# A change to a kernel

A Trainium2 kernel in Tile. Each change is traced through the code before it is run; then its result is given, and at the end why.

## The inputs

From the reference program:

~~~python
D_MODEL = 2048
BATCH = 1
SEQ = 256
DEPTH = 2
N_MIXERS = 2
GLA_HEADS = 4
GLA_DK = D_MODEL // 2
GLA_DV = D_MODEL
GLA_DK_HEAD = GLA_DK // GLA_HEADS
GLA_DV_HEAD = GLA_DV // GLA_HEADS
GLA_RANK = 16
GLA_TAU = 16.0
GLA_CHUNK = 64
FOX_HEADS = 16
FOX_HEAD_DIM = D_MODEL // FOX_HEADS
FOX_Q_BLOCK = 128
D_FF = 5632
CONV_WIDTH = 3
NORM_EPS = 1e-6
MOD_SCALE = 0.1
kernel_name = "hybrid_gla_fox_convffn_adaln"
_drawn_inputs = setup_inputs
def setup_inputs(seed: int = 0) -> dict:
    key = jax.random.key(seed)
    ks = jax.random.split(key, 24)
    n_gla = (DEPTH + 1) // 2
    n_fox = DEPTH // 2
    f32 = jnp.float32
    def w(k, shape, fan_in, scale=1.0):
        return (scale * fan_in ** -0.5) * jax.random.normal(k, shape, f32)
    def gain(k, shape):
        return 1.0 + 0.05 * jax.random.normal(k, shape, f32)
    gla_in = 2 * GLA_DK + 2 * GLA_DV + GLA_RANK
    fox_in = 4 * D_MODEL + FOX_HEADS
    return {
        "x": jax.random.normal(ks[0], (BATCH, SEQ, D_MODEL), f32),
        "c": jax.random.normal(ks[1], (BATCH, D_MODEL), f32),
        "w_mod": w(ks[2], (DEPTH, D_MODEL, 6 * D_MODEL), D_MODEL, MOD_SCALE),
        "b_mod": 0.02 * jax.random.normal(ks[3], (DEPTH, 6 * D_MODEL), f32),
        "norm_mix": gain(ks[4], (DEPTH, D_MODEL)),
        "norm_ffn": gain(ks[5], (DEPTH, D_MODEL)),
        "gla_w_in": w(ks[6], (n_gla, D_MODEL, gla_in), D_MODEL),
        "gla_w_gate": w(ks[7], (n_gla, GLA_RANK, GLA_DK), GLA_RANK),
        "gla_b_gate": 0.1 * jax.random.normal(ks[8], (n_gla, GLA_DK), f32),
        "gla_norm": gain(ks[9], (n_gla, GLA_DV)),
        "gla_w_out": w(ks[10], (n_gla, GLA_DV, D_MODEL), GLA_DV),
        "fox_w_in": w(ks[11], (n_fox, D_MODEL, fox_in), D_MODEL),
        "fox_b_f": 3.0 + 0.5 * jax.random.normal(ks[12], (n_fox, FOX_HEADS), f32),
        "fox_q_norm": gain(ks[13], (n_fox, FOX_HEAD_DIM)),
        "fox_k_norm": gain(ks[14], (n_fox, FOX_HEAD_DIM)),
        "fox_w_out": w(ks[15], (n_fox, D_MODEL, D_MODEL), D_MODEL),
        "ffn_w_up": w(ks[16], (DEPTH, D_MODEL, 2 * D_FF), D_MODEL),
        "ffn_conv_w": w(ks[17], (DEPTH, CONV_WIDTH, 2 * D_FF), CONV_WIDTH),
        "ffn_conv_b": 0.02 * jax.random.normal(ks[18], (DEPTH, 2 * D_FF), f32),
        "ffn_w_down": w(ks[19], (DEPTH, D_FF, D_MODEL), D_FF),
        "norm_final": gain(ks[20], (D_MODEL,)),
    }
def setup_inputs(seed=0):
    import zlib
    import numpy as np
    out = dict(_drawn_inputs(seed))
    spreads = {}
    factors = {'fox_q_norm': 8.0, 'fox_k_norm': 8.0, 'ffn_conv_b': 3.043}
    for name, (base, spread) in spreads.items():
        noise = np.random.default_rng([zlib.crc32(name.encode()), seed]).standard_normal(out[name].shape)
        drawn = base * np.exp(spread * noise) if base else spread * noise
        out[name] = __import__('jax').numpy.asarray(drawn.astype(out[name].dtype))
    for name, factor in factors.items():
        out[name] = (out[name] * factor).astype(out[name].dtype)
    return out
~~~

## The kernel

This version passes the check below.

~~~python
from collections import deque
from contextlib import ExitStack
import concourse.bass as bass
import concourse.tile as tile
from concourse import mybir
from concourse.masks import make_identity
from concourse._compat import with_exitstack
F32 = mybir.dt.float32
F32R = mybir.dt.float32r
I32 = mybir.dt.int32
AF = mybir.ActivationFunctionType
ALU = mybir.AluOpType
AX = mybir.AxisListType
PSUM = bass.MemoryType.PSUM
P = 128
D = 2048
T = 256
TT = T // P
KT = D // P
DFF = 5632
FT = DFF // P
EPS = 1e-6
RANK = 16
CH = 64
GH = 4
FH = 16
SECT = {"sh_m": 0, "sc_m": 1, "g_m": 2, "sh_f": 3, "sc_f": 4, "g_f": 5}
RING = 4
NBIG = 13
@with_exitstack
def kernel_body(
    ctx: ExitStack,
    tc: tile.TileContext,
    x, c, w_mod, b_mod, norm_mix, norm_ffn,
    gla_w_in, gla_w_gate, gla_b_gate, gla_norm, gla_w_out,
    fox_w_in, fox_b_f, fox_q_norm, fox_k_norm, fox_w_out,
    ffn_w_up, ffn_conv_w, ffn_conv_b, ffn_w_down, norm_final,
    out,
):
    nc = tc.nc
    ctx.enter_context(nc.allow_non_contiguous_dma(reason="small strided loads")) if hasattr(nc, "allow_non_contiguous_dma") else None
    const = ctx.enter_context(tc.tile_pool(name="const", bufs=1))
    ring = ctx.enter_context(tc.tile_pool(name="ring", bufs=RING))
    big = ctx.enter_context(tc.tile_pool(name="big", bufs=NBIG))
    accp = ctx.enter_context(tc.tile_pool(name="accp", bufs=1))
    tmp = ctx.enter_context(tc.tile_pool(name="tmp", bufs=2))
    psA = ctx.enter_context(tc.tile_pool(name="psA", bufs=6, space=PSUM))
    psM = ctx.enter_context(tc.tile_pool(name="psM", bufs=2, space=PSUM))
    cnt = [0]
    def nm(s):
        cnt[0] += 1
        return f"{s}_{cnt[0]}"
    def bigt(shape, s="big"):
        return big.tile(shape, F32, tag="s8", name=nm(s))
    def ringt(shape, s="w"):
        return ring.tile(shape, F32, tag="w", name=nm(s))
    def t2(s="t2"):
        return tmp.tile([P, 512], F32, tag="t2", bufs=4, name=nm(s))
    def t23(s="t2"):
        return t2(s).rearrange("p (j t) -> p j t", j=2)
    def t1(s="t1"):
        return tmp.tile([P, T], F32, tag="t1", bufs=5, name=nm(s))
    def split(src, s, shape, bufs=2):
        n_ = src.shape[-1]
        hi = tmp.tile(shape, F32R, tag=s + "h", bufs=bufs, name=nm(s + "h"))[:, :n_]
        lo = tmp.tile(shape, F32R, tag=s + "l", bufs=bufs, name=nm(s + "l"))[:, :n_]
        nc.scalar.copy(out=hi, in_=src)
        nc.vector.tensor_tensor(out=lo, in0=src, in1=hi.bitcast(F32), op=ALU.subtract)
        return hi, lo
    def misc():
        return psM.tile([P, 512], F32, tag="m", name=nm("pm"))
    ident = const.tile([P, P], F32, name="ident")
    make_identity(nc, ident)
    ones = const.tile([P, P], F32, name="ones")
    nc.vector.memset(ones, 1.0)
    one = ones[:, 0:1]
    tri = const.tile([P, P], F32, name="tri")
    nc.gpsimd.affine_select(out=tri, in_=ones, pattern=[[1, P]], compare_op=ALU.is_ge,
                            fill=0.0, base=0, channel_multiplier=-1)
    mgla = const.tile([P, P], F32, name="mgla")
    nc.vector.tensor_scalar_mul(mgla, tri, 1.0 / 16.0)
    nc.vector.memset(mgla[0:CH, CH:P], 0.0)
    rows = ringt([P, P], "rows")
    r0 = {}
    n = 0
    for key, src, cnt_r in (
        ("c", c.rearrange("b (r p) -> (b r) p", p=P), KT),
        ("nmix", norm_mix.rearrange("l (r p) -> (l r) p", p=P), 2 * KT),
        ("nffn", norm_ffn.rearrange("l (r p) -> (l r) p", p=P), 2 * KT),
        ("nfin", norm_final.rearrange("(r p) -> r p", p=P), KT),
        ("gnorm", gla_norm.rearrange("l (r p) -> (l r) p", p=P), KT),
        ("qn", fox_q_norm, 1),
        ("kn", fox_k_norm, 1),
    ):
        nc.sync.dma_start(out=rows[n:n + cnt_r, :], in_=src)
        r0[key] = n
        n += cnt_r
    nrows = n
    pv = misc()
    nc.tensor.transpose(pv[:, :nrows], rows[:nrows, :], ident[:nrows, :nrows])
    vec = const.tile([P, P], F32, name="vec")
    nc.vector.tensor_copy(out=vec[:, :nrows], in_=pv[:, :nrows])
    cT = const.tile([P, KT], F32, name="cT")
    cth = const.tile([P, KT], F32, name="cth")
    craw = vec[:, r0["c"]:r0["c"] + KT]
    nc.scalar.activation(cth, craw, AF.Tanh, scale=0.5)
    nc.vector.scalar_tensor_tensor(out=cth, in0=cth, scalar=1.0, in1=craw, op0=ALU.add, op1=ALU.mult)
    nc.vector.tensor_scalar_mul(cT, cth, 0.5)
    nc.vector.tensor_scalar_mul(vec[:, r0["gnorm"]:r0["gnorm"] + KT], vec[:, r0["gnorm"]:r0["gnorm"] + KT], 0.5)
    gn05 = vec[:, r0["gnorm"]:r0["gnorm"] + KT]
    nc.vector.tensor_scalar_mul(vec[:, r0["qn"]:r0["qn"] + 1], vec[:, r0["qn"]:r0["qn"] + 1], float(P) ** -0.5)
    qgain = vec[:, r0["qn"]:r0["qn"] + 1]
    kgain = vec[:, r0["kn"]:r0["kn"] + 1]
    nfin = vec[:, r0["nfin"]:r0["nfin"] + KT]
    bm = const.tile([P, 192], F32, name="bm")
    def load_bmod():
        for hh in range(2):
            br = ringt([P, P], "brow")
            nc.sync.dma_start(out=br[:96, :], in_=b_mod[hh].rearrange("(r p) -> r p", p=P))
            pb = misc()
            nc.tensor.transpose(pb[:, :96], br[:96, :], ident[:96, :96])
            nc.vector.tensor_copy(out=bm[:, hh * 96:(hh + 1) * 96], in_=pb[:, :96])
    R88 = 2 * FT
    cw = const.tile([P, 8, R88], F32, name="cw")
    def load_conv():
        cr = ringt([P, 8, P], "crow")
        nc.sync.dma_start(out=cr[:R88, 0:6, :], in_=ffn_conv_w.rearrange("l t (r p) -> r (l t) p", p=P))
        nc.sync.dma_start(out=cr[:R88, 6:8, :], in_=ffn_conv_b.rearrange("l (r p) -> r l p", p=P))
        for j0 in (0, 4):
            pc = misc()
            for j in range(4):
                nc.tensor.transpose(pc[:, j * R88:(j + 1) * R88], cr[:R88, j0 + j, :], ident[:R88, :R88])
            nc.vector.tensor_copy(out=cw[:, j0:j0 + 4, :], in_=pc[:, :4 * R88].rearrange("p (j r) -> p j r", j=4))
    bfc = const.tile([FH, 1], F32, name="bfc")
    mod = const.tile([P, 12, KT], F32, name="mod")
    bg = deque()
    def mod_tasks(l, key):
        s = SECT[key]
        st = {}
        def chunk(kt):
            def f():
                wt = ringt([P, D], "wm")
                nc.sync.dma_start(out=wt, in_=w_mod[l, kt * P:(kt + 1) * P, s * D:(s + 1) * D])
                if kt == 0:
                    st["a"] = accp.tile([P, D], F32, tag="acc", name=nm("acc"))
                    nc.vector.tensor_scalar(out=st["a"], in0=wt, scalar1=cT[:, 0:1], scalar2=None, op0=ALU.mult)
                else:
                    nc.vector.scalar_tensor_tensor(out=st["a"], in0=wt, scalar=cT[:, kt:kt + 1], in1=st["a"],
                                                   op0=ALU.mult, op1=ALU.add)
                if kt == KT - 1:
                    pm = misc()
                    for m in range(KT):
                        nc.tensor.matmul(pm[:, m:m + 1], st["a"][:, m * P:(m + 1) * P], one, start=True, stop=True)
                    dst = mod[:, l * 6 + s, :]
                    b0 = l * 96 + s * KT
                    nc.vector.tensor_tensor(out=dst, in0=pm[:, :KT], in1=bm[:, b0:b0 + KT], op=ALU.add)
                    if key[:2] == "sc":
                        gsrc = r0["nmix" if key == "sc_m" else "nffn"] + l * KT
                        nc.vector.scalar_tensor_tensor(out=dst, in0=dst, scalar=1.0, in1=vec[:, gsrc:gsrc + KT],
                                                       op0=ALU.add, op1=ALU.mult)
                    elif key[0] == "g":
                        nc.vector.tensor_scalar_add(dst, dst, 1.0)
            return f
        for kt in range(KT):
            bg.append(chunk(kt))
    def modcol(l, key, m):
        return mod[:, l * 6 + SECT[key], m:m + 1]
    side = deque()
    pace = {"bg": 0.0, "acc": 0.0, "side": 0.0, "sacc": 0.0}
    def tick():
        pace["acc"] += pace["bg"]
        while pace["acc"] >= 1.0 and bg:
            pace["acc"] -= 1.0
            bg.popleft()()
        pace["sacc"] += pace["side"]
        while pace["sacc"] >= 1.0 and side:
            pace["sacc"] -= 1.0
            side.popleft()()
    def drain_bg():
        while bg:
            bg.popleft()()
    def set_pace(nchunks):
        pace["bg"] = len(bg) / float(nchunks)
        pace["acc"] = 0.0
    def rsqrt(dst, src, scale, nn):
        v = tmp.tile([P, 16], F32, tag="rs_v", name=nm("rv"))
        t = tmp.tile([P, 16], F32, tag="rs_t", name=nm("rt"))
        v, t = v[:, :nn], t[:, :nn]
        nc.vector.tensor_scalar(out=v, in0=src, scalar1=scale, scalar2=EPS, op0=ALU.mult, op1=ALU.add)
        q = dst
        nc.vector.tensor_scalar(out=q.bitcast(I32), in0=v.bitcast(I32), scalar1=1, scalar2=None,
                                op0=ALU.logical_shift_right)
        nc.vector.tensor_scalar(out=q.bitcast(I32), in0=q.bitcast(I32), scalar1=-1.0,
                                scalar2=float(0x5F3759DF), op0=ALU.mult, op1=ALU.add)
        for _ in range(3):
            nc.vector.tensor_tensor(out=t, in0=v, in1=q, op=ALU.mult)
            nc.vector.tensor_tensor(out=t, in0=t, in1=q, op=ALU.mult)
            nc.vector.tensor_scalar(out=t, in0=t, scalar1=-0.5, scalar2=1.5, op0=ALU.mult, op1=ALU.add)
            nc.vector.tensor_tensor(out=q, in0=t, in1=q, op=ALU.mult)
    def bcast_cols(cols):
        pb = misc()
        for i, col in enumerate(cols):
            dg = tmp.tile([P, P], F32, tag="dg", name=nm("dg"))
            nc.vector.tensor_scalar(out=dg, in0=ident, scalar1=col, scalar2=None, op0=ALU.mult)
            nc.tensor.matmul(pb[:, i * P:(i + 1) * P], ones, dg, start=True, stop=True)
        return pb
    xT = const.tile([P, KT, T], F32, name="xT")
    def load_x():
        xs = []
        for tt in range(TT):
            xt = bigt([P, D], "xtok")
            nc.sync.dma_start(out=xt, in_=x[0, tt * P:(tt + 1) * P, :])
            xs.append(xt)
        for m in range(0, KT, 2):
            px = misc()
            for j in range(2):
                for tt in range(TT):
                    nc.tensor.transpose(px[:, j * T + tt * P:j * T + (tt + 1) * P],
                                        xs[tt][:, (m + j) * P:(m + j + 1) * P], ident)
            nc.scalar.copy(out=xT[:, m:m + 2, :], in_=px.rearrange("p (j t) -> p j t", j=2))
            stat(m)
    ss = {}
    def stat(m):
        sq = t23("sq") if m else None
        if m == 0:
            ss["t"] = tmp.tile([P, 2, T], F32, tag="ss", bufs=1, name=nm("ss"))
            nc.scalar.activation(ss["t"], xT[:, 0:2, :], AF.Square)
        else:
            nc.scalar.activation(sq, xT[:, m:m + 2, :], AF.Square)
            nc.vector.tensor_tensor(out=ss["t"], in0=ss["t"], in1=sq, op=ALU.add)
    def token_rstd():
        pq = misc()
        for tt in range(TT):
            for j in range(2):
                nc.tensor.matmul(pq[:, tt:tt + 1], ss["t"][:, j, tt * P:(tt + 1) * P], one,
                                 start=(j == 0), stop=(j == 1))
        rs = tmp.tile([P, 2], F32, tag="rs", name=nm("rs"))
        rsqrt(rs, pq[:, :2], 1.0 / D, 2)
        return rs
    def make_h(l, kind):
        rs = token_rstd()
        pb = bcast_cols([rs[:, 0:1], rs[:, 1:2]])
        hh = [big.tile([P, 8, T], F32R, tag="s8", name=nm("hh")) for _ in range(2)]
        hl = [big.tile([P, 8, T], F32R, tag="s8", name=nm("hl")) for _ in range(2)]
        for m in range(KT):
            t = t1("hn")
            sc, sh = modcol(l, "sc_" + kind, m), modcol(l, "sh_" + kind, m)
            hi, lo = hh[m // 8][:, m % 8, :], hl[m // 8][:, m % 8, :]
            nc.vector.tensor_tensor(out=t, in0=xT[:, m, :], in1=pb[:, :T], op=ALU.mult)
            nc.scalar.activation(hi, t, AF.Identity, scale=sc, bias=sh)
            nc.vector.tensor_scalar(out=t, in0=t, scalar1=sc, scalar2=sh, op0=ALU.mult, op1=ALU.add)
            nc.vector.tensor_tensor(out=lo, in0=t, in1=hi.bitcast(F32), op=ALU.subtract)
        return lambda kt: (hh[kt // 8][:, kt % 8, :], hl[kt // 8][:, kt % 8, :])
    def raw_operand(tiles):
        return lambda kt: split(tiles[kt // 8][:, kt % 8, :], "o", [P, T], 3)
    def load_chunk(w, kt, cols):
        wt = ringt([P, 2, 1024])
        o = 0
        for c0, cn in cols:
            nc.sync.dma_start(out=wt[:, :, o:o + cn],
                              in_=w[kt * P:(kt + 2) * P, c0:c0 + cn].rearrange("(k p) m -> p k m", p=P))
            o += cn
        return wt
    def stream_a(w, nk, cols, rhs):
        ps = [psA.tile([P, 2, T], F32, tag="a", name=nm("pa")) for _ in range(4)]
        for kt in range(0, nk, 2):
            wt = load_chunk(w, kt, cols)
            for kk in range(2):
                k = kt + kk
                rh, rl = rhs(k)
                wh, wl = split(wt[:, kk, :], "w", [P, 1024])
                for m in range(8):
                    ms = slice(m * P, (m + 1) * P)
                    o = ps[m // 2][:, m % 2, :]
                    nc.tensor.matmul(o, wh[:, ms], rh, start=(k == 0 and m % 2 == 0), stop=False,
                                     skip_group_check=True)
                    nc.tensor.matmul(o, wh[:, ms], rl, start=False, stop=False, skip_group_check=True)
                    nc.tensor.matmul(o, wl[:, ms], rh, start=False, stop=(k == nk - 1), skip_group_check=True)
            tick()
        return ps
    def stream_b(w, nk, c0, lhs):
        ps = [psA.tile([P, 512], F32, tag="a", name=nm("pb")) for _ in range(4)]
        for kt in range(0, nk, 2):
            wt = load_chunk(w, kt, [(c0, 1024)])
            for kk in range(2):
                k = kt + kk
                lh, ll = lhs(k)
                wh, wl = split(wt[:, kk, :], "w", [P, 1024])
                for tt in range(TT):
                    ts_ = slice(tt * P, (tt + 1) * P)
                    for hf in range(2):
                        hs_ = slice(hf * 512, (hf + 1) * 512)
                        o = ps[tt * 2 + hf]
                        nc.tensor.matmul(o, lh[:, ts_], wh[:, hs_], start=(k == 0), stop=False)
                        nc.tensor.matmul(o, ll[:, ts_], wh[:, hs_], start=False, stop=False)
                        nc.tensor.matmul(o, lh[:, ts_], wl[:, hs_], start=False, stop=(k == nk - 1))
            tick()
        return ps
    def load_narrow(src):
        wn = ringt([P, D], "wn")[:, :KT * 16 + 112]
        nc.vector.memset(wn[:, KT * 16:], 0.0)
        nc.sync.dma_start(out=wn[:, :KT * 16].rearrange("p (k r) -> p k r", r=16),
                          in_=src.rearrange("(k p) r -> p k r", p=P))
        return wn
    def narrow(wn, lhs):
        pa = misc()
        nh, nl = split(wn, "w", [P, 1024])
        for k in range(KT):
            lh, ll = lhs(k)
            cs = slice(k * 16, k * 16 + P)
            nc.tensor.matmul(pa[:, :T], nh[:, cs], lh, start=(k == 0), stop=False)
            nc.tensor.matmul(pa[:, :T], nh[:, cs], ll, start=False, stop=False)
            nc.tensor.matmul(pa[:, :T], nl[:, cs], lh, start=False, stop=(k == KT - 1))
        return pa
    def residual(l, key, ps, m0, last=None):
        for m in range(8):
            nc.vector.scalar_tensor_tensor(out=xT[:, m0 + m, :], in0=ps[m // 2][:, m % 2, :],
                                           scalar=modcol(l, key, m0 + m), in1=xT[:, m0 + m, :],
                                           op0=ALU.mult, op1=ALU.add)
            if m % 2 == 1:
                stat(m0 + m - 1)
    def project_out(l, w, rhs, key):
        for g in range(2):
            ps = stream_a(w, KT, [(g * 1024, 1024)], rhs)
            residual(l, key, ps, g * 8)
    def v_token_major(w, c0, lhs):
        vt = [bigt([P, D], "v") for _ in range(TT)]
        for g in range(2):
            ps = stream_b(w, KT, c0 + g * 1024, lhs)
            for tt in range(TT):
                for hf in range(2):
                    dst = vt[tt][:, g * 1024 + hf * 512:g * 1024 + (hf + 1) * 512]
                    if hf == 0:
                        nc.vector.tensor_copy(out=dst, in_=ps[tt * 2 + hf])
                    else:
                        nc.scalar.copy(out=dst, in_=ps[tt * 2 + hf])
        return vt
    def log_sigmoid(dst, z, e, bias=None):
        nc.scalar.activation(e, z, AF.Abs)
        nc.scalar.activation(e, e, AF.Exp, scale=-1.0)
        nc.scalar.activation(e, e, AF.Ln, bias=1.0)
        nc.vector.scalar_tensor_tensor(out=dst, in0=z, scalar=0.0, in1=e, op0=ALU.min, op1=ALU.subtract)
    def gla(l, h):
        w = gla_w_in[0]
        wg = bigt([P, 1024], "wg")
        nc.sync.dma_start(out=wg[0:RANK, :], in_=gla_w_gate[0])
        nc.sync.dma_start(out=wg[RANK:RANK + 1, :], in_=gla_b_gate)
        pa = narrow(load_narrow(w[:, 6144:6160]), h)
        aT = tmp.tile([RANK + 1, T], F32, tag="k1", bufs=1, name="aT")
        nc.vector.memset(aT, 1.0)
        nc.vector.tensor_copy(out=aT[:RANK, :], in_=pa[:RANK, :T])
        la = bigt([P, TT, 1024], "la")
        le = bigt([P, TT, 1024], "le")
        def gate_z(tt, hf):
            def f():
                pz = misc()
                nc.tensor.matmul(pz, aT[:, tt * P:(tt + 1) * P], wg[:RANK + 1, hf * 512:(hf + 1) * 512],
                                 start=True, stop=True)
                nc.scalar.copy(out=la[:, tt, hf * 512:(hf + 1) * 512], in_=pz)
            return f
        def gate_ls():
            for tt in range(TT):
                log_sigmoid(la[:, tt, :], la[:, tt, :], le[:, tt, :])
        eb = bigt([P, 8, T], "eb")
        enb = bigt([P, 8, T], "enb")
        ee = bigt([P, 8, 192], "ee")
        def gate_cum(f0):
            def f():
                pb = misc()
                pb3 = pb.rearrange("p (j t) -> p j t", j=2)
                for j in range(2):
                    for tt in range(TT):
                        nc.tensor.matmul(pb3[:, j, tt * P:(tt + 1) * P], la[:, tt, (f0 + j) * P:(f0 + j + 1) * P],
                                         mgla, start=True, stop=True)
                nc.scalar.activation(eb[:, f0:f0 + 2, :], pb3, AF.Exp)
                nc.scalar.activation(enb[:, f0:f0 + 2, :], pb3, AF.Exp, scale=-1.0)
                bs = t23("bs")
                nc.vector.tensor_copy(out=bs, in_=pb3)
                for j in range(2):
                    b3 = bs[:, j, :192].rearrange("p (n c) -> p n c", c=CH)
                    e3 = ee[:, f0 + j, :].rearrange("p (n c) -> p n c", c=CH)
                    nc.vector.tensor_tensor(out=e3, in0=b3[:, :, CH - 1:CH].to_broadcast([P, 3, CH]), in1=b3,
                                            op=ALU.subtract)
                nc.scalar.activation(ee[:, f0:f0 + 2, :], ee[:, f0:f0 + 2, :], AF.Exp)
            return f
        for tt in range(TT):
            for hf in range(2):
                side.append(gate_z(tt, hf))
        side.append(gate_ls)
        for f0 in range(0, 8, 2):
            side.append(gate_cum(f0))
        pace["side"], pace["sacc"] = 1.0, 0.0
        vt = v_token_major(w, 2048, h)
        while side:
            side.popleft()()
        qd = bigt([P, 8, T], "qd")
        ps = stream_a(w, KT, [(0, 1024)], h)
        for b in range(4):
            nc.vector.scalar_tensor_tensor(out=qd[:, 2 * b:2 * b + 2, :], in0=ps[b], scalar=1.0 / 16.0,
                                           in1=eb[:, 2 * b:2 * b + 2, :], op0=ALU.mult, op1=ALU.mult)
        q23 = bigt([P, 8, 192], "q23")
        dec1 = eb[:, :, 127:128].to_broadcast([P, 8, CH])
        dec2 = eb[:, :, 191:192].to_broadcast([P, 8, CH])
        nc.vector.tensor_tensor(out=q23[:, :, 0:64], in0=qd[:, :, 128:192], in1=dec1, op=ALU.mult)
        nc.vector.tensor_tensor(out=q23[:, :, 64:128], in0=qd[:, :, 192:256], in1=dec2, op=ALU.mult)
        nc.vector.tensor_tensor(out=q23[:, :, 128:192], in0=q23[:, :, 64:128], in1=dec1, op=ALU.mult)
        kinv = bigt([P, 8, T], "kinv")
        kend = bigt([P, 8, 192], "kend")
        ps = stream_a(w, KT, [(1024, 1024)], h)
        for b in range(4):
            nc.vector.tensor_tensor(out=kinv[:, 2 * b:2 * b + 2, :], in0=ps[b], in1=enb[:, 2 * b:2 * b + 2, :],
                                    op=ALU.mult)
            nc.vector.tensor_tensor(out=kend[:, 2 * b:2 * b + 2, :], in0=ps[b][:, :, :192],
                                    in1=ee[:, 2 * b:2 * b + 2, :], op=ALU.mult)
        oT = [bigt([P, 8, T], "oT") for _ in range(2)]
        pvar = tmp.tile([P, 8], F32, tag="pvar", bufs=1, name="pvar")
        grs = tmp.tile([P, 8], F32, tag="grs", bufs=1, name="grs")
        def qside(n_, m_):
            if n_ - m_ <= 1:
                return lambda f: qd[:, f, n_ * CH:(n_ + 1) * CH]
            if n_ - m_ == 2:
                return lambda f: q23[:, f, (n_ - 2) * CH:(n_ - 1) * CH]
            return lambda f: q23[:, f, 128:192]
        ats = {}
        def scores(hd):
            def f():
                pa_ = misc()
                for m_ in range(4):
                    for n_ in range(m_, 4):
                        col = n_ * CH if m_ < 2 else 256 + (n_ - 2) * CH
                        row = (m_ % 2) * CH
                        src = kinv if n_ == m_ else kend
                        qs = qside(n_, m_)
                        for j in range(2):
                            fi = 2 * hd + j
                            nc.tensor.matmul(pa_[row:row + CH, col:col + CH], src[:, fi, m_ * CH:(m_ + 1) * CH],
                                             qs(fi), start=(j == 0), stop=(j == 1))
                at = t2("at")
                nc.gpsimd.memset(at[CH:P, 0:CH], 0.0)
                nc.gpsimd.memset(at[CH:P, 256:256 + CH], 0.0)
                nc.scalar.copy(out=at[0:CH, 0:384], in_=pa_[0:CH, 0:384])
                nc.vector.tensor_copy(out=at[CH:P, CH:256], in_=pa_[CH:P, CH:256])
                nc.vector.tensor_copy(out=at[CH:P, 320:384], in_=pa_[CH:P, 320:384])
                dv = at.rearrange("p (j t) -> p j t", j=2)[:, :, 0:P]
                nc.gpsimd.affine_select(out=dv, in_=dv, pattern=[[0, 2], [1, P]], compare_op=ALU.is_ge,
                                        fill=0.0, base=0, channel_multiplier=-1)
                ats[hd] = at
            return f
        def apply(hd):
            def f():
                at = ats[hd]
                sqs = []
                for b in range(2):
                    po = misc().rearrange("p (j t) -> p j t", j=2)
                    for j in range(2):
                        fi = hd * 4 + b * 2 + j
                        nc.tensor.matmul(po[:, j, :], vt[0][:, fi * P:(fi + 1) * P], at[:, 0:256],
                                         start=True, stop=False)
                        nc.tensor.matmul(po[:, j, P:T], vt[1][:, fi * P:(fi + 1) * P], at[:, 256:384],
                                         start=False, stop=True)
                    sq = t23("gsq")
                    sqs.append(sq)
                    nc.scalar.activation(sq, po, AF.Square)
                    m0 = hd * 4 + b * 2
                    nc.vector.tensor_copy(out=oT[m0 // 8][:, m0 % 8:m0 % 8 + 2, :], in_=po)
                sq = sqs[0]
                nc.vector.tensor_tensor(out=sq, in0=sq, in1=sqs[1], op=ALU.add)
                nc.vector.tensor_tensor(out=sq[:, 0, :], in0=sq[:, 0, :], in1=sq[:, 1, :], op=ALU.add)
                pq = misc()
                for tt in range(TT):
                    nc.tensor.matmul(pq[:, tt:tt + 1], sq[:, 0, tt * P:(tt + 1) * P], one, start=True, stop=True)
                nc.vector.tensor_copy(out=pvar[:, 2 * hd:2 * hd + 2], in_=pq[:, 0:2])
            return f
        def normalise(hd):
            def f():
                if hd == 0:
                    rsqrt(grs, pvar, 1.0 / 512.0, 8)
                pb = bcast_cols([grs[:, 2 * hd:2 * hd + 1], grs[:, 2 * hd + 1:2 * hd + 2]])
                for j in range(4):
                    m = hd * 4 + j
                    o = oT[m // 8][:, m % 8, :]
                    nc.vector.scalar_tensor_tensor(out=o, in0=o, scalar=gn05[:, m:m + 1], in1=pb[:, :T],
                                                   op0=ALU.mult, op1=ALU.mult)
            return f
        order = [scores(0), scores(1)]
        for hd in range(GH):
            order.append(apply(hd))
            if hd + 2 < GH:
                order.append(scores(hd + 2))
        for hd in range(GH):
            order.append(normalise(hd))
        side.extend(order)
        pace["side"], pace["sacc"] = 1.6, 0.0
        for g in range(2):
            ps = stream_a(w, KT, [(4096 + g * 1024, 1024)], h)
            while side:
                side.popleft()()
            for b in range(4):
                th = t23("th")
                nc.scalar.activation(th, ps[b], AF.Tanh, scale=0.5)
                nc.vector.scalar_tensor_tensor(out=th, in0=th, scalar=1.0, in1=ps[b], op0=ALU.add, op1=ALU.mult)
                o = oT[g][:, 2 * b:2 * b + 2, :]
                nc.vector.tensor_tensor(out=o, in0=o, in1=th, op=ALU.mult)
        project_out(l, gla_w_out[0], raw_operand(oT), "g_m")
    def fox(l, h):
        w = fox_w_in[0]
        pf = narrow(load_narrow(w[:, 4 * D:4 * D + FH]), h)
        lf = t1("lf")[:FH, :]
        lfe = t1("lfe")[:FH, :]
        nc.vector.tensor_scalar(out=lf, in0=pf[:FH, :T], scalar1=bfc, scalar2=None, op0=ALU.add)
        log_sigmoid(lf, lf, lfe)
        cumt = tmp.tile([P, 2, FH], F32, tag="cumt", bufs=1, name="cumt")
        ncum = tmp.tile([FH, T], F32, tag="k1", bufs=1, name="ncum")
        ltok = tmp.tile([P, 2, FH], F32, tag="ltok", bufs=1, name="ltok")
        def cums():
            pl = misc()
            for tt in range(TT):
                nc.tensor.transpose(pl[:, tt * FH:(tt + 1) * FH], lf[:, tt * P:(tt + 1) * P], ident[:FH, :FH])
            nc.vector.tensor_copy(out=ltok, in_=pl[:, :2 * FH].rearrange("p (a b) -> p a b", a=2))
            pc = misc()
            nc.tensor.matmul(pc[:, 0:FH], tri, ltok[:, 0, :], start=True, stop=True)
            nc.tensor.matmul(pc[:, FH:2 * FH], ones, ltok[:, 0, :], start=True, stop=False)
            nc.tensor.matmul(pc[:, FH:2 * FH], tri, ltok[:, 1, :], start=False, stop=True)
            nc.vector.tensor_copy(out=cumt, in_=pc[:, :2 * FH].rearrange("p (a b) -> p a b", a=2))
            pn = misc()
            nc.tensor.matmul(pn[:FH, 0:P], ltok[:, 0, :], tri, start=True, stop=True)
            nc.tensor.matmul(pn[:FH, P:T], ltok[:, 0, :], ones, start=True, stop=False)
            nc.tensor.matmul(pn[:FH, P:T], ltok[:, 1, :], tri, start=False, stop=True)
            nc.vector.tensor_scalar_mul(ncum, pn[:FH, :T], -1.0)
        side.append(cums)
        pace["side"], pace["sacc"] = 1.0, 0.0
        vt = v_token_major(w, 2 * D, h)
        qT = [bigt([P, 8, T], "qT") for _ in range(2)]
        kT = [bigt([P, 8, T], "kT") for _ in range(2)]
        oT = [bigt([P, 8, T], "oTf") for _ in range(2)]
        def qk_group(c0, gain, dst):
            ps = stream_b(w, KT, c0, h)
            tok = bigt([P, 4, 512], "tok")
            var = tmp.tile([P, 16], F32, tag="qvar", name=nm("qvar"))
            rs = tmp.tile([P, 16], F32, tag="qrs", name=nm("qrs"))
            for b in range(4):
                if b % 2 == 0:
                    nc.scalar.copy(out=tok[:, b, :], in_=ps[b])
                else:
                    nc.vector.tensor_copy(out=tok[:, b, :], in_=ps[b])
            for b in range(4):
                sq = t2("sqq")
                nc.scalar.activation(sq, tok[:, b, :], AF.Square)
                nc.vector.tensor_reduce(out=var[:, b * 4:(b + 1) * 4], in_=sq.rearrange("p (h d) -> p h d", h=4),
                                        axis=AX.X, op=ALU.add)
            rsqrt(rs, var, 1.0 / P, 16)
            tok4 = tok.rearrange("p b (h d) -> p (b h) d", h=4)
            def fin(hp):
                def f():
                    pt = misc().rearrange("p (j t) -> p j t", j=2)
                    for j in range(2):
                        hh = hp * 2 + j
                        for tt in range(TT):
                            blk = (tt * 2 + hh // 4) * 4 + hh % 4
                            nc.vector.tensor_scalar(out=tok4[:, blk, :], in0=tok4[:, blk, :],
                                                    scalar1=rs[:, blk:blk + 1], scalar2=None, op0=ALU.mult)
                            nc.tensor.transpose(pt[:, j, tt * P:(tt + 1) * P], tok4[:, blk, :], ident)
                    nc.scalar.activation(dst[:, hp * 2:hp * 2 + 2, :], pt, AF.Identity, scale=gain)
                return f
            for hp in range(4):
                side.append(fin(hp))
        pts = {}
        def soft(hd):
            def f():
                q_ = qT[hd // 8][:, hd % 8, :]
                k_ = kT[hd // 8][:, hd % 8, :]
                sel = ident[:FH, hd:hd + 1].to_broadcast([FH, P])
                p_ = misc()
                nc.tensor.matmul(p_[:, 0:P], q_[:, 0:P], k_[:, 0:P], start=True, stop=False)
                nc.tensor.matmul(p_[:, 0:P], sel, ncum[:, 0:P], start=False, stop=True)
                nc.tensor.matmul(p_[:, P:3 * P], q_[:, P:T], k_, start=True, stop=False)
                nc.tensor.matmul(p_[:, P:3 * P], sel, ncum, start=False, stop=True)
                s = t2("s")
                nc.vector.tensor_scalar(out=s[:, 0:P], in0=p_[:, 0:P], scalar1=cumt[:, 0, hd:hd + 1],
                                        scalar2=None, op0=ALU.add)
                nc.vector.tensor_scalar(out=s[:, P:3 * P], in0=p_[:, P:3 * P], scalar1=cumt[:, 1, hd:hd + 1],
                                        scalar2=None, op0=ALU.add)
                dv = s.rearrange("p (j t) -> p j t", j=2)[:, :, 0:P]
                nc.gpsimd.affine_select(out=dv, in_=dv, pattern=[[0, 2], [-1, P]], compare_op=ALU.is_ge,
                                        fill=-3.0e38, base=0, channel_multiplier=1)
                mx = tmp.tile([P, 8], F32, tag="mx", name=nm("mx"))
                nc.vector.tensor_reduce(out=mx[:, 0:1], in_=s[:, 0:P], axis=AX.X, op=ALU.max)
                nc.vector.tensor_reduce(out=mx[:, 1:2], in_=s[:, P:3 * P], axis=AX.X, op=ALU.max)
                nc.vector.tensor_scalar_mul(mx[:, 2:4], mx[:, 0:2], -1.0)
                nc.scalar.activation(s[:, 0:P], s[:, 0:P], AF.Exp, bias=mx[:, 2:3], accum_out=mx[:, 4:5])
                nc.scalar.activation(s[:, P:3 * P], s[:, P:3 * P], AF.Exp, bias=mx[:, 3:4], accum_out=mx[:, 5:6])
                nc.vector.reciprocal(out=mx[:, 6:8], in_=mx[:, 4:6])
                nc.vector.tensor_scalar(out=s[:, 0:P], in0=s[:, 0:P], scalar1=mx[:, 6:7], scalar2=None, op0=ALU.mult)
                nc.vector.tensor_scalar(out=s[:, P:3 * P], in0=s[:, P:3 * P], scalar1=mx[:, 7:8], scalar2=None,
                                        op0=ALU.mult)
                pts[hd] = s
            return f
        def apply(hd):
            def f():
                s = pts.pop(hd)
                p_ = misc()
                for b in range(3):
                    nc.tensor.transpose(p_[:, b * P:(b + 1) * P], s[:, b * P:(b + 1) * P], ident)
                pt = t2("pt")[:, :3 * P]
                nc.scalar.copy(out=pt, in_=p_[:, :3 * P])
                po = misc()
                nc.tensor.matmul(po[:, 0:T], vt[0][:, hd * P:(hd + 1) * P], pt[:, 0:T], start=True, stop=False)
                nc.tensor.matmul(po[:, P:T], vt[1][:, hd * P:(hd + 1) * P], pt[:, T:3 * P], start=False, stop=True)
                nc.scalar.activation(oT[hd // 8][:, hd % 8, :], po[:, :T], AF.Copy, scale=0.5)
            return f
        def attend(g):
            hs_ = range(g * 8, g * 8 + 8)
            side.append(soft(hs_[0]))
            for hd in hs_:
                if hd + 1 < hs_[-1] + 1:
                    side.append(soft(hd + 1))
                side.append(apply(hd))
        pace["side"] = 1.0
        qk_group(0, qgain, qT[0])
        qk_group(D, kgain, kT[0])
        attend(0)
        pace["side"] = 1.5
        qk_group(1024, qgain, qT[1])
        qk_group(D + 1024, kgain, kT[1])
        attend(1)
        pace["side"] = 2.0
        for g in range(2):
            ps = stream_a(w, KT, [(3 * D + g * 1024, 1024)], h)
            if g == 1:
                while side:
                    side.popleft()()
            for b in range(4):
                th = t23("thf")
                nc.scalar.activation(th, ps[b], AF.Tanh, scale=0.5)
                o = oT[g][:, 2 * b:2 * b + 2, :]
                nc.vector.scalar_tensor_tensor(out=o, in0=th, scalar=1.0, in1=o, op0=ALU.add, op1=ALU.mult)
        project_out(l, fox_w_out[0], raw_operand(oT), "g_m")
    def ffn(l, h):
        w = ffn_w_up[l]
        act = [bigt([P, 8, T], "act") for _ in range((FT + 7) // 8)]
        def conv(ps, r):
            y = t1("y")
            nc.scalar.activation(y, ps, AF.Identity, scale=cw[:, l * 3 + 2, r:r + 1], bias=cw[:, 6 + l, r:r + 1])
            nc.vector.scalar_tensor_tensor(out=y[:, 1:], in0=ps[:, :T - 1], scalar=cw[:, l * 3 + 1, r:r + 1],
                                           in1=y[:, 1:], op0=ALU.mult, op1=ALU.add)
            nc.vector.scalar_tensor_tensor(out=y[:, 2:], in0=ps[:, :T - 2], scalar=cw[:, l * 3, r:r + 1],
                                           in1=y[:, 2:], op0=ALU.mult, op1=ALU.add)
            return y
        def gate(ps, m, dst):
            y = conv(ps, m)
            th = t1("gth")
            nc.scalar.activation(th, y, AF.Tanh, scale=0.5)
            nc.vector.scalar_tensor_tensor(out=dst, in0=th, scalar=1.0, in1=y, op0=ALU.add, op1=ALU.mult)
        def val(ps, m, sg, dst):
            y = conv(ps, FT + m)
            nc.vector.scalar_tensor_tensor(out=dst, in0=sg, scalar=0.5, in1=y, op0=ALU.mult, op1=ALU.mult)
        for g in range(5):
            sg = bigt([P, 8, T], "sg")
            ps = stream_a(w, KT, [(g * 1024, 1024)], h)
            for m in range(8):
                gate(ps[m // 2][:, m % 2, :], g * 8 + m, sg[:, m, :])
            ps = stream_a(w, KT, [(DFF + g * 1024, 1024)], h)
            for m in range(8):
                val(ps[m // 2][:, m % 2, :], g * 8 + m, sg[:, m, :], act[g][:, m, :])
        sg = bigt([P, 8, T], "sg")
        ps = stream_a(w, KT, [(5 * 1024, 512), (DFF + 5 * 1024, 512)], h)
        for m in range(4):
            gate(ps[m // 2][:, m % 2, :], 40 + m, sg[:, m, :])
            val(ps[2 + m // 2][:, m % 2, :], 40 + m, sg[:, m, :], act[5][:, m, :])
        for g in range(2):
            ps = stream_a(ffn_w_down[l], FT, [(g * 1024, 1024)], raw_operand(act))
            residual(l, "g_f", ps, g * 8)
    load_bmod()
    mod_tasks(0, "sc_m")
    drain_bg()
    load_x()
    mod_tasks(0, "sh_m")
    drain_bg()
    mod_tasks(0, "g_m")
    mod_tasks(0, "sc_f")
    mod_tasks(0, "sh_f")
    set_pace(64)
    h = make_h(0, "m")
    gla(0, h)
    drain_bg()
    load_conv()
    nc.sync.dma_start(out=bfc, in_=fox_b_f.rearrange("o r -> r o"))
    mod_tasks(0, "g_f")
    mod_tasks(1, "sc_m")
    mod_tasks(1, "sh_m")
    set_pace(132)
    h = make_h(0, "f")
    ffn(0, h)
    drain_bg()
    mod_tasks(1, "g_m")
    mod_tasks(1, "sc_f")
    mod_tasks(1, "sh_f")
    set_pace(80)
    h = make_h(1, "m")
    fox(1, h)
    drain_bg()
    mod_tasks(1, "g_f")
    set_pace(80)
    h = make_h(1, "f")
    ffn(1, h)
    rs = token_rstd()
    for m in range(KT):
        nc.vector.tensor_scalar(out=xT[:, m, :], in0=xT[:, m, :], scalar1=nfin[:, m:m + 1], scalar2=None,
                                op0=ALU.mult)
    ot = [bigt([P, D], "ot") for _ in range(TT)]
    for m in range(0, KT, 4):
        for tt in range(TT):
            pt = misc()
            for j in range(4):
                nc.tensor.transpose(pt[:, j * P:(j + 1) * P], xT[:, m + j, tt * P:(tt + 1) * P], ident)
            dst = ot[tt][:, m * P:(m + 4) * P]
            if tt == 0:
                nc.vector.tensor_scalar(out=dst, in0=pt, scalar1=rs[:, 0:1], scalar2=None, op0=ALU.mult)
            else:
                nc.scalar.activation(dst, pt, AF.Copy if False else AF.Identity, scale=rs[:, 1:2])
            nc.sync.dma_start(out=out[0, tt * P:(tt + 1) * P, m * P:(m + 4) * P], in_=dst)
_INS = ["x", "c", "w_mod", "b_mod", "norm_mix", "norm_ffn", "gla_w_in", "gla_w_gate", "gla_b_gate", "gla_norm",
        "gla_w_out", "fox_w_in", "fox_b_f", "fox_q_norm", "fox_k_norm", "fox_w_out", "ffn_w_up", "ffn_conv_w",
        "ffn_conv_b", "ffn_w_down", "norm_final"]
_OUTS = [((1, T, D), "float32")]
def kernel(**inputs):
    import numpy as _np
    import concourse.bacc as _bacc
    import concourse.tile as _tile
    from concourse import mybir as _mybir
    from concourse.bass_utils import run_bass_kernel_spmd as _run
    nc = _bacc.Bacc("TRN2", target_bir_lowering=False, num_devices=1)
    arrays, args = {}, []
    for name in _INS:
        a = _np.ascontiguousarray(inputs[name])
        arrays[f"in_{name}_dram"] = a
        args.append(nc.dram_tensor(f"in_{name}_dram", a.shape, _mybir.dt.from_np(a.dtype), kind="ExternalInput").ap())
    for i, (shape, dtype) in enumerate(_OUTS):
        dt = _mybir.dt.from_np(_np.dtype(dtype))
        args.append(nc.dram_tensor(f"out_{i}_dram", shape, dt, kind="ExternalOutput").ap())
    with _tile.TileContext(nc) as tc:
        kernel_body(tc, *args)
    r = _run(nc, [arrays], core_ids=[0])
    return r.results[0]["out_0_dram"]
~~~

## The check

Each version is built for the chip and then run in the instruction-level simulator with its race detector on. The run must end, and the outputs must be finite and agree with the reference within bounds. A version can fail by a data race, a semaphore race, a deadlock, NaN or inf, wrong values, a read of memory that it has not written, or a refusal by the build. The simulator fills memory that was never written with NaN and refuses most reads of bytes that still belong to an earlier tile. Tile gives a tile its slot at its first write; tiles of one tag take their slots in the order in which the code first writes them, while other ready work may be reordered; a deadlock over slots is found when the kernel is built.

## Change 1, to the kernel above

~~~diff
--- before.py
+++ after.py
@@ -59,11 +59,18 @@
     def t23(s="t2"):
         return t2(s).rearrange("p (j t) -> p j t", j=2)
     def t1(s="t1"):
-        return tmp.tile([P, T], F32, tag="t1", bufs=5, name=nm(s))
+        return tmp.tile([P, T], F32, tag="t1", bufs=4, name=nm(s))
     def split(src, s, shape, bufs=2):
         n_ = src.shape[-1]
         hi = tmp.tile(shape, F32R, tag=s + "h", bufs=bufs, name=nm(s + "h"))[:, :n_]
         lo = tmp.tile(shape, F32R, tag=s + "l", bufs=bufs, name=nm(s + "l"))[:, :n_]
+        nc.scalar.copy(out=hi, in_=src)
+        nc.vector.tensor_tensor(out=lo, in0=src, in1=hi.bitcast(F32), op=ALU.subtract)
+        return hi, lo
+    def split_w(src):
+        n_ = src.shape[-1]
+        hi = tmp.tile([P, 1024], F32R, tag="wh", bufs=3, name=nm("wh"))[:, :n_]
+        lo = tmp.tile([P, 1024], F32R, tag="wl", bufs=2, name=nm("wl"))[:, :n_]
         nc.scalar.copy(out=hi, in_=src)
         nc.vector.tensor_tensor(out=lo, in0=src, in1=hi.bitcast(F32), op=ALU.subtract)
         return hi, lo
@@ -252,7 +259,7 @@
             nc.vector.tensor_tensor(out=lo, in0=t, in1=hi.bitcast(F32), op=ALU.subtract)
         return lambda kt: (hh[kt // 8][:, kt % 8, :], hl[kt // 8][:, kt % 8, :])
     def raw_operand(tiles):
-        return lambda kt: split(tiles[kt // 8][:, kt % 8, :], "o", [P, T], 3)
+        return lambda kt: split(tiles[kt // 8][:, kt % 8, :], "o", [P, T], 2)
     def load_chunk(w, kt, cols):
         wt = ringt([P, 2, 1024])
         o = 0
@@ -268,7 +275,7 @@
             for kk in range(2):
                 k = kt + kk
                 rh, rl = rhs(k)
-                wh, wl = split(wt[:, kk, :], "w", [P, 1024])
+                wh, wl = split_w(wt[:, kk, :])
                 for m in range(8):
                     ms = slice(m * P, (m + 1) * P)
                     o = ps[m // 2][:, m % 2, :]
@@ -285,7 +292,7 @@
             for kk in range(2):
                 k = kt + kk
                 lh, ll = lhs(k)
-                wh, wl = split(wt[:, kk, :], "w", [P, 1024])
+                wh, wl = split_w(wt[:, kk, :])
                 for tt in range(TT):
                     ts_ = slice(tt * P, (tt + 1) * P)
                     for hf in range(2):
@@ -304,7 +311,7 @@
         return wn
     def narrow(wn, lhs):
         pa = misc()
-        nh, nl = split(wn, "w", [P, 1024])
+        nh, nl = split_w(wn)
         for k in range(KT):
             lh, ll = lhs(k)
             cs = slice(k * 16, k * 16 + P)
@@ -638,37 +645,44 @@
     def ffn(l, h):
         w = ffn_w_up[l]
         act = [bigt([P, 8, T], "act") for _ in range((FT + 7) // 8)]
-        def conv(ps, r):
+        def conv(u, r):
             y = t1("y")
-            nc.scalar.activation(y, ps, AF.Identity, scale=cw[:, l * 3 + 2, r:r + 1], bias=cw[:, 6 + l, r:r + 1])
-            nc.vector.scalar_tensor_tensor(out=y[:, 1:], in0=ps[:, :T - 1], scalar=cw[:, l * 3 + 1, r:r + 1],
+            nc.scalar.activation(y, u, AF.Identity, scale=cw[:, l * 3 + 2, r:r + 1], bias=cw[:, 6 + l, r:r + 1])
+            nc.vector.scalar_tensor_tensor(out=y[:, 1:], in0=u[:, :T - 1], scalar=cw[:, l * 3 + 1, r:r + 1],
                                            in1=y[:, 1:], op0=ALU.mult, op1=ALU.add)
-            nc.vector.scalar_tensor_tensor(out=y[:, 2:], in0=ps[:, :T - 2], scalar=cw[:, l * 3, r:r + 1],
+            nc.vector.scalar_tensor_tensor(out=y[:, 2:], in0=u[:, :T - 2], scalar=cw[:, l * 3, r:r + 1],
                                            in1=y[:, 2:], op0=ALU.mult, op1=ALU.add)
             return y
-        def gate(ps, m, dst):
-            y = conv(ps, m)
-            th = t1("gth")
-            nc.scalar.activation(th, y, AF.Tanh, scale=0.5)
-            nc.vector.scalar_tensor_tensor(out=dst, in0=th, scalar=1.0, in1=y, op0=ALU.add, op1=ALU.mult)
-        def val(ps, m, sg, dst):
-            y = conv(ps, FT + m)
-            nc.vector.scalar_tensor_tensor(out=dst, in0=sg, scalar=0.5, in1=y, op0=ALU.mult, op1=ALU.mult)
+        def gate(u, m):
+            def f():
+                y = conv(u, m)
+                th = t1("gth")
+                nc.scalar.activation(th, y, AF.Tanh, scale=0.5)
+                nc.vector.scalar_tensor_tensor(out=u, in0=th, scalar=1.0, in1=y, op0=ALU.add, op1=ALU.mult)
+            return f
+        def val(u, m, sg):
+            def f():
+                y = conv(u, FT + m)
+                nc.vector.scalar_tensor_tensor(out=act[m // 8][:, m % 8, :], in0=sg, scalar=0.5, in1=y,
+                                               op0=ALU.mult, op1=ALU.mult)
+            return f
+        def drain_psum(ps):
+            u = bigt([P, 8, T], "u")
+            for b in range(4):
+                nc.scalar.copy(out=u[:, 2 * b:2 * b + 2, :], in_=ps[b])
+            return u
+        pace["side"], pace["sacc"] = 1.0, 0.0
         for g in range(5):
-            sg = bigt([P, 8, T], "sg")
-            ps = stream_a(w, KT, [(g * 1024, 1024)], h)
-            for m in range(8):
-                gate(ps[m // 2][:, m % 2, :], g * 8 + m, sg[:, m, :])
-            ps = stream_a(w, KT, [(DFF + g * 1024, 1024)], h)
-            for m in range(8):
-                val(ps[m // 2][:, m % 2, :], g * 8 + m, sg[:, m, :], act[g][:, m, :])
-        sg = bigt([P, 8, T], "sg")
-        ps = stream_a(w, KT, [(5 * 1024, 512), (DFF + 5 * 1024, 512)], h)
-        for m in range(4):
-            gate(ps[m // 2][:, m % 2, :], 40 + m, sg[:, m, :])
-            val(ps[2 + m // 2][:, m % 2, :], 40 + m, sg[:, m, :], act[5][:, m, :])
+            ug = drain_psum(stream_a(w, KT, [(g * 1024, 1024)], h))
+            side.extend(gate(ug[:, m, :], g * 8 + m) for m in range(8))
+            uv = drain_psum(stream_a(w, KT, [(DFF + g * 1024, 1024)], h))
+            side.extend(val(uv[:, m, :], g * 8 + m, ug[:, m, :]) for m in range(8))
+        u = drain_psum(stream_a(w, KT, [(5 * 1024, 512), (DFF + 5 * 1024, 512)], h))
+        side.extend(gate(u[:, m, :], 40 + m) for m in range(4))
+        side.extend(val(u[:, 4 + m, :], 40 + m, u[:, m, :]) for m in range(4))
         for g in range(2):
             ps = stream_a(ffn_w_down[l], FT, [(g * 1024, 1024)], raw_operand(act))
+            assert not side
             residual(l, "g_f", ps, g * 8)
     load_bmod()
     mod_tasks(0, "sc_m")
~~~

### Trace

1. The hunks in order.
 - `t1` goes from bufs 5 to 4 (tag "t1", 1 KiB per slot).
 - New `split_w`: tag "wh" with 3 slots (was 2) and "wl" with 2, each 4 KiB.
 - `raw_operand`: tags "oh" and "ol" go from 3 slots to 2.
 - `stream_a`, `stream_b` and `narrow` call `split_w` instead of `split(..., "w", ...)`.
 - `ffn`: `conv`, `gate` and `val` now read an SBUF tile `u` (pool big, tag "s8"). `gate` and `val` return closures queued on `side`, and `drain_psum` copies four psA banks into `u`. `sg` disappears, the gate result goes in place into `u`, and `act` is indexed by `m // 8`, `m % 8`. An `assert not side` follows each down stream.

2. Space: a net +4 KiB for "wh", −1 KiB for "t1", −2 KiB for "oh"/"ol", so +1 KiB. Bytes per partition, small tiles padded to 32:
 - const: five 512 tiles (2560), `cT` and `cth` 128, `bm` 768, `cw` 2816, `bfc` 32, `mod` 768, `xT` 16384. Sum 23456.
 - ring 4 × 8192 = 32768; big 13 × 8192 = 106496; accp 8192.
 - tmp: t2 8192, t1 4096, wh 12288, wl 8192, oh+ol 4096, rs_v+rs_t 256, dg 1024, ss 2048, rs 64, k1 1024, pvar+grs 64, cumt+ltok 256, qvar+qrs 256, mx 64. Sum 41920.
 - Total 212832. The Trainium skill's SBUF page gives about 208 KiB usable on trn2 (224 less 16 of descriptor scratch), which is 212992. The total is under by 160 bytes.
 So it fits on the printed tiles, but narrowly. Any small reserve made outside the printed pools is not visible. This stays as the residual risk.

3. Tag consistency. Is any "wh" tile still made with bufs=2? The three users of `split(..., "w", ...)` were `stream_a`, `stream_b` and `narrow`, and all are replaced. `split` now serves only `raw_operand`, always with bufs 2. `narrow` passes 16·16+112 = 368 columns, inside `[:, :n_]` of 1024. Its `nh` stays live for 16 k steps while no other "wh" tile is needed. Closed.

4. Fewer "o" slots. Per k, `rhs(k)` makes one oh and one ol, read by the 24 matmuls of that k. With two slots, k+2 waits for the matmuls of k, and those need only tiles of k. The wh/wl pair of k is made right after, and its slots free with the matmuls of k−3 and k−2. No wait points forward. Closed.

5. Fewer "t1" slots. In `make_h` one `hn` lives per m. In `fox`, `lf` and `lfe` are two, and no other t1 tile is first written until the next `make_h`; `lf` ends in `cums`. In `ffn`, a gate task needs y and gth, a val task needs y. The most needed to progress is two of four. Closed.

6. Queue pacing. `pace["side"], pace["sacc"] = 1.0, 0.0`. Is `side` empty at entry? `gla` drains it with `while side`, and `fox` does at `g == 1`. A stream with KT=16 ticks 8 times.
 - Gate stream g=0: `side` is empty, so `sacc` climbs to 8 and nothing pops.
 - Then `ug` is drained and 8 gates are queued. Val stream g=0, tick 1: `sacc` = 9, all 8 gates pop, `sacc` = 1, reaching 8 by tick 8.
 - Gate stream g=1, tick 1: the 8 vals of g=0 pop. Same for g=2, 3, 4.
 - Last up stream, tick 1: the vals of g=4 pop; afterwards 4 gates and 4 vals are queued.
 - First down stream, tick 1 (after k=0 and 1): all 8 pop.
 So the pace is a burst rather than one per tick, yet each task follows its producers. `assert not side` holds at g=0 and g=1. `side.extend` consumes the generator at once, and the closure arguments `u`, `m`, `sg` are bound by the call.

7. Are `act` reads preceded by writes? Down stream: k=0..39 read act[0..4], whose last vals popped in the last up stream. act[5] rows 0..3 are written by m=40..43 at tick 1 of the down stream; they are read at k=40..43 through `tiles[kt // 8][:, kt % 8, :]`, traced 19 ticks later. Rows 4..7 of act[5] are never read because FT=44. Closed by `act[m // 8][:, m % 8, :]`.

8. In-place gate. `conv(u, m)` reads `u` three times into y: ScalarE over all T columns, then two VectorE adds over shifted slices. Then `out=u, in0=th, in1=y` overwrites `u`; row m is not read raw again. `val` reads `sg = ug[:, m, :]` as its first input, popped after all gates of that group. For the last group, gates use u rows 0..3 and vals conv rows 4..7. Rows 4..7 come from `ps[2]`, `ps[3]`, which hold the DFF+5120 columns: weight columns 512..1023 give m=4..7. Channel FT+40+m fits. The 0.5 factor is still applied once. Values match.

9. Slots of "s8" (13). h holds 4 through the up projections. At group g: acts 0..g−1, `ug`, `uv`, then act[g].
 - g=0: 4+0+2+1 = 7.
 - g=2: 4+2+2+1 = 9.
 - g=4: 4+4+2+1 = 11.
 - Last: 4+5 acts, u, act[5] = 11, with ug4/uv4 finished by the vals of g=4.
 First-write order is ug0, uv0, act0, ug1, and so on; no tile needs a slot held by a later one. In the following `make_h(1,"m")`, 4 tiles are wanted while at most six acts and an old u remain, and these end with the down streams. `make_h(0,"f")` follows gla, whose tiles finish by `project_out`. No cycle.

10. PSUM. `drain_psum` reads each `ps[b]` as [P,2,T], one 2 KiB bank, right after the stream; psA has 6 banks and each stream takes 4, so the next stream takes two free ones and waits for ScalarE copies of the previous. Those copies wait only for matmuls and for a "s8" slot, which step 9 shows available. The group opening `start=(k == 0 and m % 2 == 0)` is unchanged; the Trainium skill's PSUM page says a matmul without first_mm overwrites where the bits are clear, so the odd half is sound.

11. Operand legality. `nc.scalar.copy` from a PSUM bank to SBUF fp32; activations read SBUF with [P,1] scale and bias; `scalar_tensor_tensor` takes `u` and `y`, both from partition 0, so the Vector page's differing-quadrant hazard does not arise. No GpSimd access to PSUM is added. `bg` tasks use "w", "acc" and "m", none of them taken by the side tasks. Closed.

12. Weighing. No data, slot or order fault is found. The riskiest new access is the late write of act[5] beside the down stream's read, closed by the pops at tick 1 against k=40. What remains is the 160-byte margin of step 2, where the printed tiles stay under the limit. The forecast is that the version builds and agrees with the reference.

Verdict before the run: it passes the check (chance of passing: 83 in 100).

### Result

The version passed the check.

## Why change 1 passed

A near version was refused by the build:

~~~text
ValueError: Not enough space for pool "tmp" with 35.9375 kb per partition, max_allocated=0 in MemoryType.SB. There was 32.9375 kb per partition left
  Pool allocated at kernel.py:46
  line 756, in kernel: kernel_body(tc, *args)
~~~

From that version to this one:

~~~diff
--- before.py
+++ after.py
@@ -26,5 +26,5 @@
 FH = 16
 SECT = {"sh_m": 0, "sc_m": 1, "g_m": 2, "sh_f": 3, "sc_f": 4, "g_f": 5}
-RING = 5
+RING = 4
 NBIG = 13
 @with_exitstack
@@ -60,5 +60,5 @@
         return t2(s).rearrange("p (j t) -> p j t", j=2)
     def t1(s="t1"):
-        return tmp.tile([P, T], F32, tag="t1", bufs=5, name=nm(s))
+        return tmp.tile([P, T], F32, tag="t1", bufs=4, name=nm(s))
     def split(src, s, shape, bufs=2):
         n_ = src.shape[-1]
@@ -71,5 +71,5 @@
         n_ = src.shape[-1]
         hi = tmp.tile([P, 1024], F32R, tag="wh", bufs=3, name=nm("wh"))[:, :n_]
-        lo = src.bitcast(F32R)
+        lo = tmp.tile([P, 1024], F32R, tag="wl", bufs=2, name=nm("wl"))[:, :n_]
         nc.scalar.copy(out=hi, in_=src)
         nc.vector.tensor_tensor(out=lo, in0=src, in1=hi.bitcast(F32), op=ALU.subtract)
@@ -260,5 +260,5 @@
         return lambda kt: (hh[kt // 8][:, kt % 8, :], hl[kt // 8][:, kt % 8, :])
     def raw_operand(tiles):
-        return lambda kt: split(tiles[kt // 8][:, kt % 8, :], "o", [P, T], 3)
+        return lambda kt: split(tiles[kt // 8][:, kt % 8, :], "o", [P, T], 2)
     def load_chunk(w, kt, cols):
         wt = ringt([P, 2, 1024])
~~~

The change could most easily have broken on SBUF space.

`split_w` gives "wh" a third 4096-byte slot. `t1` with `bufs=4` gives back 1024 bytes, and `raw_operand` with 2 slots gives back 2048. The "tmp" pool therefore grows by 1024 bytes, to 41920, which is 40.9375 KiB.

The near version's message fixes the limit. Its "tmp" has no "wl" tag (`lo = src.bitcast(F32R)`), five "t1" slots and three "oh"/"ol" slots, which is 36800 bytes, the 35.9375 kb printed. With `RING = 5` only 32.9375 kb was left, 3 KiB short.

`RING = 4` returns one 8192-byte ring slot, so 40.9375 kb is left. That is exactly what "tmp" now needs, with nothing spare. Restoring "wl" costs 8192 bytes, and the two smaller `bufs` values return 3072. Keeping either old count beside the third "wh" slot would exceed the space (not run).

The rule, that a pool must fit in what remains per partition, comes from the message. The sizes come from the code.

The smaller counts still leave enough slots: in each k, `raw_operand` makes one "oh" and one "ol". A gate needs two "t1" tiles.

On a chip. No chip run of this version is shown, and a pass in the simulator leaves that open.

The trace in hindsight. The forecast was right. Step 2 decided it: its tile sum, 212832 bytes, is correct, and its "tmp" part of 41920 agrees with the message once the near version's differences are applied.

Step 2's "The total is under by 160 bytes" is false, as is step 12's "160-byte margin". The message leaves 33728 bytes after 179104 bytes of other pools, so the limit is 212832 and the spare is 0.

The result settles the doubt about "any small reserve made outside the printed pools": 160 bytes of 208 KiB were not available, and the version still fits. What holds those 160 bytes is not printed.

To carry over. When a change adds a slot to one tag and takes slots from others in an almost full SBUF, add all pools up in bytes and treat the Trainium skill's "≈208 KiB" as approximate, since here the builder offered 160 bytes less.
